# A change to a kernel

A Trainium2 kernel in raw Bass. Each change is traced through the code before it is run; then its result is given, and at the end why.

## The inputs

From the reference program:

~~~python
D_MODEL = 1024
BATCH = 1
SEQ = 256
DEPTH = 1
DEC_BATCH = 1
DEC_SEQ = 1024
PAST_LEN = 128
H_RET = 4
DK_RET = 128
DV_RET = 128
RET_CHUNK = 128
H_HG = 4
DK_HG = 128
DV_HG = 128
HG_CHUNK = 64
N_EXPERTS = 16
CAPACITY_FACTOR = 2
D_EXPERT = 2048
ROPE_BASE = 10000.0
NORM_EPS = 1e-6
RET_QK = H_RET * DK_RET
RET_V = H_RET * DV_RET
HG_K = H_HG * DK_HG
HG_V = H_HG * DV_HG
COL_SIZES = [RET_QK, RET_QK, RET_V, RET_V, HG_K, HG_V, HG_K, HG_K, HG_V, D_MODEL, D_MODEL]
D_IN = int(sum(COL_SIZES))
kernel_name = "hybrid_bidir_retention_hgrn2_ec_moe"
_drawn_inputs = setup_inputs
def setup_inputs(seed: int = 0) -> dict:
    key = jax.random.key(seed)
    ks = jax.random.split(key, 24)
    nrm = lambda k, shape, scale: jax.random.normal(k, shape, jnp.float32) * scale
    gain = lambda k, shape: 1.0 + 0.01 * jax.random.normal(k, shape, jnp.float32)
    L, D = DEPTH, D_MODEL
    return {
        "x_prompt": nrm(ks[0], (BATCH, SEQ, D), 1.0),
        "x_sample": nrm(ks[1], (DEC_BATCH, DEC_SEQ, D), 1.0),
        "c_prompt": nrm(ks[2], (BATCH, D), 1.0),
        "c_sample": nrm(ks[3], (DEC_BATCH, D), 1.0),
        "w_ada": nrm(ks[4], (L, D, 6 * D), 0.5 * D ** -0.5),
        "b_ada": nrm(ks[5], (L, 6 * D), 0.01),
        "g_pre1": gain(ks[6], (L, D)),
        "g_post1": gain(ks[7], (L, D)),
        "w_in": nrm(ks[8], (L, D, D_IN), D ** -0.5),
        "gn_ret": gain(ks[9], (L, RET_V)),
        "gn_hg": gain(ks[10], (L, HG_V)),
        "lb_logits": nrm(ks[11], (L + 1, HG_K), 0.5),
        "w_br_ret": nrm(ks[12], (L, RET_V, D), RET_V ** -0.5),
        "w_br_hg": nrm(ks[13], (L, HG_V, D), HG_V ** -0.5),
        "w_out": nrm(ks[14], (L, D, D), D ** -0.5),
        "g_pre2": gain(ks[15], (L, D)),
        "g_post2": gain(ks[16], (L, D)),
        "w_router": nrm(ks[17], (L, D, N_EXPERTS), D ** -0.5),
        "w_gate": nrm(ks[18], (L, N_EXPERTS, D, D_EXPERT), D ** -0.5),
        "w_up": nrm(ks[19], (L, N_EXPERTS, D, D_EXPERT), D ** -0.5),
        "w_down": nrm(ks[20], (L, N_EXPERTS, D_EXPERT, D), D_EXPERT ** -0.5),
    }
def setup_inputs(seed=0):
    import zlib
    import numpy as np
    out = dict(_drawn_inputs(seed))
    spreads = {}
    factors = {'g_pre1': 2.843,
     'g_post1': 3.163,
     'gn_ret': 6.272,
     'gn_hg': 5.029,
     'g_pre2': 2.682,
     'g_post2': 8.0}
    for name, (base, spread) in spreads.items():
        noise = np.random.default_rng([zlib.crc32(name.encode()), seed]).standard_normal(out[name].shape)
        drawn = base * np.exp(spread * noise) if base else spread * noise
        out[name] = __import__('jax').numpy.asarray(drawn.astype(out[name].dtype))
    for name, factor in factors.items():
        out[name] = (out[name] * factor).astype(out[name].dtype)
    return out
~~~

## The kernel

This version passes the check below. Parts that the changes do not touch are left out, as marked.

~~~python
from contextlib import ExitStack
import numpy as np
import concourse.bass as bass
from concourse import mybir
F32 = mybir.dt.float32
F32R = mybir.dt.float32r
U32 = mybir.dt.uint32
U8 = mybir.dt.uint8
ALU = mybir.AluOpType
ACT = mybir.ActivationFunctionType
AX_X = mybir.AxisListType.X
P = 128
D = 1024
KC = D // P
SEQS = (256, 1024)
NTOK = sum(SEQS)
NT = NTOK // P
TILE_GROUP = [1 if t < SEQS[1] // P else 0 for t in range(NT)]
NS_T = SEQS[1] // P
FIRST_TILE = [TILE_GROUP.index(g) for g in range(2)]
LAST_TILE = [NT - 1 - TILE_GROUP[::-1].index(g) for g in range(2)]
# ... lines 22 to 25 left out
EPS = 1e-6
HIGH_BITS = 0xFFFFF000
LOG_FORGET_MIN = -20.0
NE = 16
DE = 2048
CAPS = tuple(2 * s // NE for s in SEQS)
# ... lines 32 to 34 left out
FB_N = DE // 512
NBLK = NE * FB_N
# ... lines 37 to 71 left out
def ada_rows(pe, out, c_pad, w, i):
    for x in range(2):
        k = 2 * i + x
        for g in range(4):
            mm = pe.matmul(out[32 * g:32 * g + 32, 0:D // 4], c_pad[:, k], w[:, x, g * (D // 4):(g + 1) * (D // 4)],
                           start=(k == 0), stop=(k == KC - 1), tile_position=(0, 32 * g))
    return mm
def phase_modulation(nc, t):
    with ExitStack() as ctx:
        sb = lambda n, s, d=F32: ctx.enter_context(nc.sbuf_tensor(n, s, d))
# ... lines 82 to 86 left out
        PARTS = 5
        NJ = PARTS * PER
        QW = D // 4
# ... lines 90 to 92 left out
        x_sb = sb("x_sb", [P, NT, D])
# ... lines 94 to 97 left out
        w_ring = sb("w_ring", [P, NW, 2, D])
        bias = sb("bias", [P, PARTS, QW])
# ... lines 100 to 108 left out
        s_c, s_bias, s_small, s_masks = sem("c"), sem("bias"), sem("small"), sem("masks")
# ... lines 110 to 112 left out
        s_cols, s_ss, s_var, s_rstd, s_xn = sem("cols"), sem("ss"), sem("var"), sem("rstd"), sem("xn")
# ... lines 114 to 121 left out
        def evacuate(eng, u):
            tl, hf = divmod(u, 2)
            g = TILE_GROUP[tl]
            eng.wait_ge(s_xt, u + 1)
            for c in range(4):
# ... lines 127 to 129 left out
                if u % 2 == 0:
                    ins = eng.activation(dst, src, ACT.Identity, scale=a, bias=b)
                else:
                    ins = eng.tensor_scalar(dst, src, a, b, ALU.mult, ALU.add)
# ... lines 134 to 139 left out
        def _(sp):
# ... lines 141 to 147 left out
            def load_x(i):
                g = TILE_GROUP[2 * i]
# ... lines 150 to 245 left out
        def _(act):
            with nc.allow_non_contiguous_dma(reason="vectors into columns, once"):
# ... lines 248 to 257 left out
                for r in range(2):
                    act.dma_start(bias[r:P:32], t.b_ada[0][0:PARTS * D].rearrange("(v g x) -> g v x", g=4, x=QW)).then_inc(s_bias, 16)
# ... lines 260 to 262 left out
            def squares(i):
                act.wait_ge(s_x[i], 16)
                for tl in (2 * i, 2 * i + 1):
                    act.drain()
                    act.activation(square[:, 0:D], x_sb[:, tl], ACT.Square,
                                   accum_out=ssum[:, tl:tl + 1]).then_inc(s_ss, 1)
            def root(i):
                act.wait_ge(s_var, i + 1)
                act.activation(ssum[:, 2 * i:2 * i + 2], ssum[:, 2 * i:2 * i + 2], ACT.Sqrt).then_inc(s_rstd, 1)
# ... lines 272 to 281 left out
            root(0)
            squares(1)
            root(1)
            act.wait_ge(s_cols, 1)
            for tl in range(NT):
# ... lines 287 to 291 left out
                if tl in (1, 3, 5):
                    root(tl // 2 + 2)
# ... lines 294 to 300 left out
        def _(pool):
            pool.memset(c_pad[:], 0.0)
            pool.memset(bias[:], 0.0)
# ... lines 304 to 312 left out
        def _(dve):
            def head_columns():
                dve.wait_ge(s_lb, 2)
                dve.tensor_copy(t.head_cols[:, :, 0], lb_low[:])
                dve.tensor_scalar(t.head_cols[:, :, 1], lb_low[:], -1.0, 1.0, ALU.mult, ALU.add)
                dve.tensor_copy(t.head_cols[:, :, 2], gn_cols[:, 0])
                dve.tensor_copy(t.head_cols[:, :, 3], gn_cols[:, 1])
            def rows(v):
                dve.wait_ge(s_mod, PER * (v + 1))
                dve.tensor_tensor(mod[:, v], ps_mod[v][:, 0:QW], bias[:, v], ALU.add).then_inc(s_modsb, 1)
            def scale_shift(n, scale, shift):
                dve.wait_ge(s_col, n + 1)
                for r in range(2):
# ... lines 326 to 328 left out
                    dve.scalar_tensor_tensor(out=scale[:, :, r].rearrange("p (g h) -> p g h", h=2), in0=sc, scalar=1.0,
                                             in1=pre_cols[:, n].rearrange("p (g h) -> p g h", h=2),
                                             op0=ALU.add, op1=ALU.mult)
# ... lines 332 to 336 left out
            def variance(i):
                v = ssum[:, 2 * i:2 * i + 2]
                dve.wait_ge(s_ss, 2 * i + 2)
                dve.tensor_scalar(v, v, 1.0 / D, EPS, ALU.mult, ALU.add)
                dve.drain()
                dve.reciprocal(v, v).then_inc(s_var, 1)
# ... lines 343 to 388 left out
def phase_heads(nc, t):
    with ExitStack() as ctx:
        sb = lambda n, s, d=F32: ctx.enter_context(nc.sbuf_tensor(n, s, d))
# ... lines 392 to 402 left out
        qT = sb("qT", [P, NTOK])
        val = sb("val", [P, NT, P])
        fac = sb("fac", [P, 2, 2, NTOK])
# ... lines 406 to 413 left out
        rqkT = sb("rqkT", [P, 2, NTOK])
# ... lines 415 to 418 left out
        keys_of = [v[:, 0:2 * NTOK].rearrange("p (m n) -> p m n", m=2) for v in pair[::-1]]
# ... lines 420 to 441 left out
        s_prob, s_state, s_y = sem("prob"), sem("state"), sem("y")
# ... lines 443 to 553 left out
        def tensor(pe):
# ... lines 555 to 653 left out
            def outputs(n, mixer, pr, values, qd, st):
                for g in range(3):
# ... lines 656 to 669 left out
                    mm.then_inc(s_y, 1)
# ... lines 671 to 741 left out
        def scalar(act):
# ... lines 743 to 747 left out
            def forget(n, d, b):
# ... lines 749 to 752 left out
                act.activation(keys_of[n % 2][:, d, o:o + m], bank_a(u)[:, 0:m], ACT.Sigmoid, scale=-1.0).then_inc(s_aact, 1)
            def log_forget(n, d):
# ... lines 755 to 757 left out
                act.activation(logfs[n % 2][:, d, :, 1:129], tiles(fac[:, 0, d]), ACT.Ln,
                               scale=t.head_cols[:, n, 1:2], bias=t.head_cols[:, n, 0:1]).then_inc(s_ln, 1)
# ... lines 760 to 782 left out
            def exps(n, i):
# ... lines 784 to 793 left out
                elif kind == "leaf":
                    near, far = (queries, keys) if x == 0 else (keys, queries)
                    act.activation(far, near, ACT.Exp, scale=-1.0)
# ... lines 797 to 811 left out
            def ret_keys(n, p):
                if p == 0:
                    act.wait_ge(s_in, 16 * (n + 2))
                for x in range(2):
                    act.wait_ge(s_rot, n * NT + 2 * p + x + 1)
                    for d in range(2):
                        act.activation(rk_dec[:, d, 2 * p + x], qk[:, x, 1], ACT.Identity,
                                       scale=ret_c[:, 384 + d:385 + d]).then_inc(s_kd, 1)
# ... lines 820 to 824 left out
            def copy_outputs(n, mixer):
                for g in range(3):
                    o, m = TGRP[g]
                    act.wait_ge(s_y, 6 * n + 3 * mixer + g + 1)
                    act.activation(ysb[:, mixer, o:o + m], tiles(bank_s(n, SU_Y[mixer] + g)[:, 0:m * P]),
                                   ACT.Copy).then_inc(s_ycopy, 1)
            def root(n, mixer):
                act.wait_ge(s_rec, 2 * n + mixer + 1)
                act.activation(rstd[:, mixer], rstd[:, mixer], ACT.Sqrt).then_inc(s_sqrt, 1)
            act.sem_inc(s_high, 3)
            for n in range(HEADS):
# ... lines 836 to 898 left out
                root(n, 0)
                root(n, 1)
# ... lines 901 to 907 left out
        def gpsimd(pool):
            for n in range(HEADS):
                for tl in range(NT):
# ... lines 911 to 918 left out
                    pool.tensor_tensor(o[:, :, 1], ms[:, :, 0], mc[:, :, 1], ALU.add).then_inc(s_rot, 1)
        def vector(dve):
# ... lines 921 to 930 left out
            def scan(n, d):
# ... lines 932 to 936 left out
                for tl in range(NT):
                    row = logfs[n % 2][:, d, tl, 1:129]
                    dve.tensor_tensor_scan(row, ones[:], row, 0.0, ALU.mult, ALU.add)
# ... lines 940 to 997 left out
            def mask(n, i):
# ... lines 999 to 1002 left out
                if kind == "leaf":
# ... lines 1004 to 1006 left out
                    else:
# ... lines 1008 to 1010 left out
                        dve.tensor_tensor(diag[:], diag[:], tv, ALU.add)
# ... lines 1012 to 1020 left out
            def rotate(n, p, x):
# ... lines 1022 to 1028 left out
                place = tl - FIRST_TILE[TILE_GROUP[tl]]
                for k in range(2):
                    ins = dve.tensor_tensor(m12[:, k].rearrange("p (a x) -> p a x", a=4),
                                            bank_a(u)[:, 256 * x:256 * (x + 1)].rearrange("p (a x) -> p a x", a=4),
                                            rot[:, place, k].unsqueeze(1).to_broadcast([P, 4, 64]), ALU.mult)
# ... lines 1034 to 1037 left out
            def chain(n, su0, st, decay, between={}):
                for k in range(4):
# ... lines 1040 to 1043 left out
                    for x, tl in enumerate(part):
# ... lines 1045 to 1048 left out
                        else:
                            dve.scalar_tensor_tensor(out=st[:, d, to], in0=st[:, d, tl], scalar=decay(d, tl),
                                                     in1=src, op0=ALU.mult, op1=ALU.add)
# ... lines 1052 to 1071 left out
            def moments(n, mixer):
# ... lines 1073 to 1082 left out
                if mixer == 0:
                    dve.tensor_tensor(r, mv[:, 0, :, 0], mv[:, 0, :, 0], ALU.mult)
                    dve.drain()
                    dve.scalar_tensor_tensor(out=r, in0=r, scalar=EPS, in1=mv[:, 0, :, 1],
                                             op0=ALU.add, op1=ALU.add)
                else:
                    dve.tensor_scalar(r, mv[:, 1, :, 1], EPS, None, ALU.add)
                dve.drain()
                dve.reciprocal(r, r).then_inc(s_rec, 1)
# ... lines 1092 to 1199 left out
def place(nc, at, *specs):
    with ExitStack() as s:
        if at > 0:
            s.enter_context(nc.sbuf_tensor(f"gap_{specs[0][0]}", [P, int(256 * at)], F32))
        return [s.enter_context(nc.sbuf_tensor(n, shape, kind)) for n, shape, kind in specs]
def phase_branch_gates(nc, t):
    sem = lambda n: t.stack.enter_context(nc.semaphore("z_" + n))
# ... lines 1207 to 1209 left out
    sig, = place(nc, 191.5, ("sig", [P, 3, NTOK], F32))
    yT_high, w_br_first = place(nc, 144.5, ("yT_high", [P, 2, HEADS, SEQS[1]], F32R), ("w_br_first", [P, 2, HEADS, P], F32R))
    yT_low, w_br_low = place(nc, 104, ("yT_low", [P, 2, HEADS, SEQS[1]], F32R), ("w_br_low", [P, 2, 2, HEADS, P], F32R))
# ... lines 1213 to 1302 left out
def weight_pieces():
    order = []
    for b in range(NBLK + 1):
        if b < NBLK:
# ... lines 1307 to 1310 left out
PIECES_W = weight_pieces()
NPW = len(PIECES_W)
RAW = 10
SPLIT = 4
def load_piece(sp, t, s):
    kind, b, i = PIECES_W[s]
    e, fb = divmod(b, FB_N)
    slot = t.ring[:, s % RAW]
# ... lines 1319 to 1322 left out
    for h, src in enumerate(halves):
        dst = slot[:, h * 1024:(h + 1) * 1024].rearrange("p (c f) -> p c f", c=src.shape[1])
        sp.dma_start(dst, src).then_inc(t.s_ring[s % RAW], 16)
def phase_tail(nc, t):
    CS, CP = CAPS[1], CAPS[0]
    NSAMPLE = SEQS[1]
    NPROMPT = SEQS[0]
    HALF = NSAMPLE // 2
# ... lines 1331 to 1335 left out
    PER, QW = 4, D // 4
    sem = lambda n: t.stack.enter_context(nc.semaphore("t_" + n))
    bank = t.bank
    mergedS, part, w_out_raw = place(nc, 0, ("mergedS", [P, KC, NSAMPLE], F32), ("part", [P, 2, 2, 512], F32),
                                     ("w_out_raw", [P, KC, D], F32))
    _, mergedP, w_out_low, gate = place(nc, 0, ("merged_place", [P, KC, NSAMPLE], F32), ("mergedP", [P, KC, NPROMPT], F32),
                                        ("w_out_low", [P, KC, D], F32R), ("gate1", [P, 2, D], F32))
    w_br_high, sig = place(nc, 80, ("w_br_high", [P, 2, 2, HEADS, P], F32R), ("sig_g", [P, NR, 2, 512], F32))
    yT_low, yT_high, w_br_first, w_br_low = t.yT_low, t.yT_high, t.w_br_first, t.w_br_low
    w_out_high_7, = place(nc, 100, ("w_out_high_7", [P, D], F32R))
    w_r, = place(nc, 144, ("w_r", [P, KC, NE], F32))
    w_out_high_0, = place(nc, 176.5, ("w_out_high", [P, KC - 1, D], F32R))
    w_out_high = [w_out_high_0[:, c] for c in range(KC - 1)] + [w_out_high_7[:]]
    yp_raw, _, wp_raw_01 = place(nc, 0, ("yp_raw", [P, 2, HEADS, NPROMPT], F32), ("yp_place", [P, 2048], F32),
                                 ("wp_raw_01", [P, 2, 2, HEADS, P], F32))
    yp_low, yp_high, wp_low_01, wp_high_01 = place(
        nc, 0, ("yp_low", [P, 2, HEADS, NPROMPT], F32R), ("yp_high", [P, 2, HEADS, NPROMPT], F32R),
        ("wp_low_01", [P, 2, 2, HEADS, P], F32R), ("wp_high_01", [P, 2, 2, HEADS, P], F32R))
    m_high, junk, zero, part_p = place(nc, 80, ("m_high", [P, 2, KC, P], F32R), ("junk", [P, D], F32), ("zero", [P, D], F32),
                                       ("part_p", [P, 2, 512], F32))
    x, x1, normed, m_low = place(nc, 104, ("x_r", [P, 3, D], F32), ("x1_r", [P, 3, D], F32), ("normed", [P, 2, D], F32),
                                 ("m_low", [P, 2, KC, P], F32R))
    wp_high_3, _, wp_high_2 = place(nc, 104, ("wp_high_3", [P, 2, HEADS, P], F32R), ("x_place", [P, D], F32),
                                    ("wp_high_2", [P, 2, HEADS, P], F32R))
    h2T, w_a, sig_p, ss, var, std = place(
        nc, 144.5, ("h2T", [P, 2, KC, P], F32), ("w_ada_a", [P, 2, D], F32), ("sig_p", [P, 2, 512], F32),
        ("ss_r", [P, 2, NT, 2], F32), ("var_r", [P, 2, NT], F32), ("std_r", [P, 2, NT], F32))
    (lg_s, lg_p, mx_s, mx_p, aff_p, best_s, best_p, found_s, found_p, foundf_s, foundf_p, flip, quarter, four, four_ident,
     cols_s, cols_p, first, place_s, c_pad, bias, post, row) = place(
        nc, 165,
        ("lg_s", [P, QT, 2, NE], F32), ("lg_p", [P, 2, NE], F32), ("mx_s", [P, NS_T], F32), ("mx_p", [P, 2], F32),
        ("aff_p", [NE, NPROMPT], F32), ("best_s", [2 * NE, CS], F32), ("best_p", [NE, CP], F32),
        ("found_s", [2 * NE, CS], U32), ("found_p", [NE, CP], U32), ("foundf_s", [2 * NE, CS], F32),
        ("foundf_p", [NE, CP], F32), ("flip", [P, P], F32), ("quarter", [P, 1], F32), ("four", [P, 2, NE], F32),
        ("four_ident", [CP, P], F32), ("cols_s", [P, 2, 2 * NE], F32), ("cols_p", [CP, 2, NE], F32),
        ("first", [P, NE], F32), ("place_s", [P, NE], F32), ("c_pad_c", [P, KC, 32], F32),
        ("bias_c", [P, QW], F32), ("post_c", [P, QW], F32), ("row_c", [P, QW], F32))
    aff_s, = place(nc, 204.5, ("aff_s", [2 * NE, HALF], F32))
    wp_raw_23, = place(nc, 152.5, ("wp_raw_23", [P, 2, 2, HEADS, P], F32))
    wp_low_23, = place(nc, 152.5, ("wp_low_23", [P, 2, 2, HEADS, P], F32R))
    wp_raw = [wp_raw_01[:, 0], wp_raw_01[:, 1], wp_raw_23[:, 0], wp_raw_23[:, 1]]
    wp_low = [wp_low_01[:, 0], wp_low_01[:, 1], wp_low_23[:, 0], wp_low_23[:, 1]]
    wp_high = [wp_high_01[:, 0], wp_high_01[:, 1], wp_high_2[:], wp_high_3[:]]
    rows_s, rows_q, xs_low, xs_high, we_high_2, we_low_2, we_high_3, we_low_3, we_low_1 = place(
        nc, 80, ("rows_s", [CS, D], F32), ("rows_q", [P, D], F32), ("xs_low", [P, 2, KC, CS], F32R),
        ("xs_high", [P, 2, KC, CS], F32R), ("we_high_2", [P, 2048], F32R), ("we_low_2", [P, 2048], F32R),
        ("we_high_3", [P, 2048], F32R), ("we_low_3", [P, 2048], F32R), ("we_low_1", [P, 2048], F32R))
    gate2, xp, silu_p, hid_p, hT_high, hT_low, hT_p, out_s, out_p, tick = place(
        nc, 144.5, ("gate2", [P, 2, D], F32), ("xp", [P, 2, KC, CP], F32), ("silu_p", [P, P], F32), ("hid_p", [P, P], F32),
        ("hidT_high", [P, 4, CS], F32R), ("hidT_low", [P, 4, CS], F32R), ("hidT_p", [P, 4, CP], F32),
        ("out_s", [CS, D], F32), ("out_p", [P, 256], F32), ("tick", [1, 2], F32))
    we_high_0, we_low_0, we_high_1, xs, silu_s, hid_s = place(
        nc, 176.5, ("we_high_0", [P, 2048], F32R), ("we_low_0", [P, 2048], F32R), ("we_high_1", [P, 2048], F32R),
        ("xs", [P, 4, CS], F32), ("silu_s", [CS, 512], F32), ("hid_s", [CS, 512], F32))
    w_high = [we_high_0, we_high_1, we_high_2, we_high_3]
# ... lines 1391 to 1396 stand in the diff
    ps_aff, ps_is, ps_ip = bank[7], bank[3], bank[0]
    ps_yp, ps_p, ps_g, ps_u, ps_h, ps_x = bank[0], bank[1], bank[2], bank[3], bank[4], bank[7]
    ps_y = [bank[5], bank[6]]
    def pair(tl):
        return ps[tl % 2 if tl < NS_T else (tl + 1) % 2]
    s_mm, s_free, s_part, s_add = (sem(n) for n in ("mm", "free", "part", "add"))
    s_wo, s_wohigh, s_wolow = sem("wo"), sem("wohigh"), sem("wolow")
    s_ylow, s_bhigh, s_blow = t.s_ylow, t.s_bhigh, t.s_blow
    s_sig = [sem(f"sig{i}") for i in range(NR)]
    s_next = sem("next")
    names = ("mhigh", "mlow", "o", "ss", "var", "std", "scaled", "gated", "x1", "ss2", "var2", "std2", "n", "t", "ta", "tv", "l",
             "sm", "exp", "aff", "at", "zero", "st", "split",
             "smp", "expp", "affp", "atp", "pad", "rows", "m", "mc", "gate", "gstore", "flip",
             "f", "it", "icols", "ib", "fp", "itp", "icolsp", "ibp", "idxs", "idxp", "idxq", "first",
             "yp", "yphigh", "yplow", "wphigh", "wplow", "pm", "pp", "padd", "ph", "pl", "cleared")
    s = {n: sem("r" + n) for n in names}
    s_x = [sem(f"xin{i}") for i in range(3)]
    s_x1d, s_nd = [sem(f"x1d{i}") for i in range(3)], [sem(f"nd{i}") for i in range(2)]
    s_wa = sem("wa")
    s_wp = [sem(f"wp{i}") for i in range(NWP)]
    s_sigp = [sem(f"sigp{i}") for i in range(2)]
    spare = list(t.head_sems)
    again = lambda n: spare.pop()
    s_high, s_low, s_used = again("high"), again("low"), again("used")
    s_pg, s_pd = again("pg"), again("pd")
    s_silu, s_silup, s_hid, s_hidp = again("silu"), again("silup"), again("hid"), again("hidp")
    s_ht, s_hth, s_htl, s_htp = again("ht"), again("hth"), again("htl"), again("htp")
    s_xt, s_xev, s_xh, s_xl = again("xt"), again("xev"), again("xh"), again("xl")
    s_rows, s_rows_first = again("erows"), again("erows_first")
# ... lines 1426 to 1431 stand in the diff
    first_d = {b: k for k, (kind, b, i) in enumerate(PIECES_W) if kind == "d" and i == 0}
    first_gu = {b: k for k, (kind, b, i) in enumerate(PIECES_W) if kind == "gu" and i == 0}
    def piece_split(k):
        return (s_plow, 1) if k == 3 else (s_low, k + 1 if k < 3 else k)
    def x_round(b):
        return b // FB_N + 1, b % FB_N - 1
    def has_x(b):
        return b < NBLK and b % FB_N >= 1 and b // FB_N + 1 < NE
    def rows(tl):
        g = TILE_GROUP[tl]
        o = (tl - FIRST_TILE[g]) * P
        return xin[g][o:o + P]
    def sync(sp):
        def load_sig(u):
            if u >= NR:
# ... lines 1447 to 1473 left out
        def load_prompt_sig(n):
            if n >= 2:
                sp.wait_ge(s["pp"], n - 1)
            sp.dma_start(sig_p[:, n % 2].rearrange("p (z n) -> p z n", z=2), t.sig_dram[n][:, :, NSAMPLE:NTOK]).then_inc(s_sigp[n % 2], 16)
# ... lines 1478 to 1489 left out
        sp.dma_start(gate[:], t.gates_dram[0].unsqueeze(0).to_broadcast([P, 2, D])).then_inc(s_next, 16)
# ... lines 1491 to 1495 left out
        for tl in range(3):
            load_rows(tl)
        sp.wait_ge(s["zero"], 1)
        sp.dma_start(t.moe_dram.rearrange("(t p) d -> p t d", p=P),
                     zero[:].unsqueeze(1).to_broadcast([P, NT, D])).then_inc(s["st"], 16)
# ... lines 1501 to 1504 left out
        for r in range(2):
            sp.dma_start(bias[r:P:32], t.b_ada[0][5 * D:6 * D].rearrange("(g x) -> g x", x=QW)).then_inc(s["rows"], 16)
            sp.dma_start(post[r:P:32], t.g_post2[0].rearrange("(g x) -> g x", x=QW)).then_inc(s["rows"], 16)
        for tl in range(NS_T - 1):
# ... lines 1509 to 1512 left out
            if tl == 4:
                sp.wait_ge(s["mhigh"], NS_T)
                sp.wait_ge(s["mlow"], NS_T)
                for m in range(2):
                    sp.dma_start(yp_raw[:, m], t.yT_dram[m].rearrange("h p n -> p h n")[:, :, NSAMPLE:NTOK]).then_inc(s["yp"], 16)
# ... lines 1518 to 1535 left out
        for tl in range(NS_T, NT):
# ... lines 1537 to 1551 left out
        for j in range(5, 9):
            load_piece(sp, t, j)
        sp.wait_ge(s["gated"], 1)
        sp.wait_ge(s["scaled"], NT)
        load_piece(sp, t, 9)
        store_tile(NS_T + 1)
        store_normed(NS_T + 1)
        sp.wait_ge(s["gstore"], 32)
        sp.wait_ge(s["st"], 16)
        sp.wait_ge(s["l"], NT)
        sp.dma_start(gate2[:], t.gates_dram[1].unsqueeze(0).to_broadcast([P, 2, D])).then_inc(s_last, 16)
        for k in range(RAW, NPW):
            kind, b, i = PIECES_W[k - RAW]
            sp.wait_ge(s_pg if kind == "gu" else s_pd, b + 1)
            load_piece(sp, t, k)
        sp.wait_ge(s_pg, NBLK)
# ... lines 1568 to 1574 stand in the diff
            pool.wait_ge(s_part, u + 1)
            pool.tensor_tensor(mergedS[:, n, b * 512:(b + 1) * 512], part[:, u % 2, 0], part[:, u % 2, 1],
                               ALU.add).then_inc(s_add, 1)
        def residual(tl):
            pool.wait_ge(s["scaled"], tl + 1)
            if tl >= NS_T:
                gated(tl)
            pool.wait_ge(s_x[tl % 3], 16 * (tl // 3 + 1))
            pool.tensor_tensor(x1[:, tl % 3], x1[:, tl % 3], x[:, tl % 3], ALU.add).then_inc(s["x1"], 1)
        def gated(tl):
            pool.wait_ge(s["scaled"], tl + 1)
            pool.tensor_tensor(x1[:, tl % 3], x1[:, tl % 3], gate[:, TILE_GROUP[tl]], ALU.mult)
            pool.drain()
            pool.sem_inc(s["gated"], 1)
        def prompt_merge(n):
            pool.wait_ge(s["pp"], n + 1)
            pool.tensor_tensor(mergedP[:, n], part_p[:, n % 2, 0:NPROMPT], part_p[:, n % 2, NPROMPT:2 * NPROMPT],
                               ALU.add).then_inc(s["padd"], 1)
# ... lines 1593 to 1596 left out
        pool.memset(bias[:], 0.0)
# ... lines 1598 to 1601 left out
        for tl in range(NS_T - 1):
# ... lines 1603 to 1625 left out
        pool.tensor_tensor(row[:], row[:], bias[:], ALU.add)
# ... lines 1627 to 1630 left out
        def take_waits():
            pool.tensor_tensor(tick[:, 1:2], tick[:, 0:1], tick[:, 0:1], ALU.add)
            pool.drain()
        def gather(rows, idx, e, done, source=t.xn_dram):
            pool.indirect_dma_start(out=rows[:], out_offset=None, in_=source,
                                    in_offset=bass.IndirectOffsetOnAxis(ap=idx[:, e:e + 1], axis=0)).then_inc(done, 16)
# ... lines 1637 to 1645 left out
        gather(rows_s, t.idx_s, 0, s_rows_first, t.xn_dram[0:NSAMPLE])
        for k in range(2):
            pool.wait_ge(s_nd[k], 16 * len(range(k, NT, 2)))
        pool.wait_ge(s_high, 4)
        pool.tensor_tensor(w_low[3][:], t.ring[:, 3], w_high[3][:], ALU.subtract).then_inc(s_plow, 1)
        pool.wait_ge(s["idxp"], 1)
        gather(rows_p, t.idx_p, 0, s_rows)
        pool.wait_ge(s["idxq"], 1)
        pool.memset(tick[:], 0.0)
        pool.drain()
        gather_both(1)
        for e in range(NE):
            if e + 2 < NE:
                gather_both(e + 2)
            pool.wait_ge(s_oprompt, e + 1)
# ... lines 1661 to 1673 stand in the diff
        def merge(u):
            n, b = divmod(u, 2)
            o = b * 512
            if u >= 2:
                pe.wait_ge(s_free, u - 1)
            if b == 0:
                pe.wait_ge(s_blow, n + 1)
            for z in range(2):
                if n == 0:
                    pe.wait_ge(s_ylow, 2 * b + z + 1)
                wh = w_br_first if n == 0 else w_br_high[:, n % 2]
                for c in range(HEADS):
                    mm = split_products(pe, ps[u % 2][z][:], wh[:, z, c], w_br_low[:, n % 2, z, c],
                                        yT_high[:, 1 - z, c, o:o + 512], yT_low[:, 1 - z, c, o:o + 512],
                                        c == 0, c == HEADS - 1)
            mm.then_inc(s_mm, 1)
        def out_part(tl, hf, c0=0, c1=KC):
# ... lines 1691 to 1713 left out
        def route(tl):
            pe.wait_ge(s["ta"], tl + 1)
            pe.wait_ge(s["tv"], tl + 1)
            for c in range(KC):
                mm = pe.matmul(ps_l[:, tl * NE:(tl + 1) * NE], h2T[:, tl % 2, c], w_r[:, c], start=(c == 0), stop=(c == KC - 1))
# ... lines 1719 to 1765 left out
        for k in range(QT):
            mm = pe.transpose(ps_aff[0:2 * NE, k * P:(k + 1) * P], lg_s[:, k].rearrange("p h e -> p (h e)"), t.ident[:])
# ... lines 1768 to 1786 left out
        pe.transpose(ps_is[:, 0:2 * NE], best_s[:], t.ident[0:2 * NE, 0:2 * NE])
        pe.transpose(ps_is[:, 2 * NE:4 * NE], foundf_s[:], t.ident[0:2 * NE, 0:2 * NE]).then_inc(s["it"], 1)
        pe.wait_ge(s["flip"], 32)
        pe.wait_ge(s["icols"], 1)
        for k in range(2):
            mm = pe.matmul(ps_is[:, (4 + k) * NE:(5 + k) * NE], flip[:], cols_s[:, k, NE:2 * NE], start=True, stop=True)
# ... lines 1793 to 1845 left out
        def gate_up_prompt(b):
# ... lines 1847 to 1851 left out
            for c in range(KC):
                k0 = first_gu[b] + c // 2
                w = t.ring[:, k0 % RAW].rearrange("p (m c f) -> p m c f", m=2, c=2)
# ... lines 1855 to 1858 left out
        def down_prompt(b):
# ... lines 1860 to 1863 left out
            for k in range(4):
                w = t.ring[:, (first_d[b] + k // 2) % RAW, (k % 2) * 1024:(k % 2 + 1) * 1024]
# ... lines 1866 to 1870 left out
        def down(b, i):
            k0 = first_d[b] + i
            begin, end = b % FB_N == 0, b % FB_N == FB_N - 1
            if i == 0:
                pe.wait_ge(s_htl, b + 1)
                if begin and b >= FB_N:
                    pe.wait_ge(s_oact, b // FB_N)
                    pe.wait_ge(s_odve, b // FB_N)
# ... lines 1879 to 1892 left out
        for k in range(2):
            mm = pe.transpose(ps_ip[0:NE, k * P:(k + 1) * P], lg_p[:, k], t.ident[:])
# ... lines 1895 to 1900 left out
        pe.transpose(ps_ip[0:CP, 256:256 + NE], best_p[:], t.ident[0:NE, 0:NE])
        pe.transpose(ps_ip[0:CP, 256 + NE:256 + 2 * NE], foundf_p[:], t.ident[0:NE, 0:NE]).then_inc(s["itp"], 1)
        keep_busy(bank[5], 10)
        pe.wait_ge(s["icolsp"], 1)
        for k in range(2):
            mm = pe.matmul(ps_ip[:, 384 + k * NE:384 + (k + 1) * NE], four_ident[:], cols_p[:, k], start=True, stop=True)
# ... lines 1907 to 1919 left out
        for b in range(2, NBLK + 1):
            if b < NBLK:
# ... lines 1922 to 1926 left out
            if b < NBLK:
# ... lines 1928 to 1933 left out
    def scalar(act):
# ... lines 1935 to 1956 left out
        def squares(tl):
            act.wait_ge(s["o"], tl + 1)
            for hf in range(2):
                ins = act.activation(junk[:, hf * 512:(hf + 1) * 512], pair(tl)[hf][:], ACT.Square,
                                     accum_out=ss[:, 0, tl, hf:hf + 1])
            ins.then_inc(s["ss"], 1)
        def root(tl):
            act.wait_ge(s["var"], tl + 1)
            act.activation(std[:, 0, tl:tl + 1], var[:, 0, tl:tl + 1], ACT.Sqrt).then_inc(s["std"], 1)
        def scaled(tl):
# ... lines 1967 to 1969 left out
            for hf in range(2):
                sl = slice(hf * 512, (hf + 1) * 512)
                ins = act.activation(x1[:, tl % 3, sl], pair(tl)[hf][:], ACT.Identity, scale=std[:, 0, tl:tl + 1])
            ins.then_inc(s["scaled"], 1)
        def norm_squares(tl):
            act.wait_ge(s["x1"], tl + 1)
            act.drain()
            act.activation(junk[:], x1[:, tl % 3], ACT.Square, accum_out=ss[:, 1, tl, 0:1]).then_inc(s["ss2"], 1)
        def norm_rows(tl):
            act.wait_ge(s["var2"], tl + 1)
            act.activation(std[:, 1, tl:tl + 1], var[:, 1, tl:tl + 1], ACT.Sqrt)
# ... lines 1981 to 1984 left out
            act.activation(normed[:, tl % 2], x1[:, tl % 3], ACT.Identity, scale=std[:, 1, tl:tl + 1]).then_inc(s["n"], 1)
# ... lines 1986 to 1988 left out
        def modulate(tl, hf=0):
            act.wait_ge(s["t"], 2 * tl + 1 + hf)
            g = TILE_GROUP[tl]
            if tl >= 2:
                act.wait_ge(s["l"], tl - 1)
            for c in range(4):
                ins = act.activation(h2T[:, tl % 2, 4 * hf + c], ps_t[hf][:, c * P:(c + 1) * P], ACT.Identity,
                                     scale=t.scale2[:, 4 * hf + c, g:g + 1], bias=t.shift2[:, 4 * hf + c, g:g + 1])
# ... lines 1997 to 2020 left out
        for k in range(NS_T):
            act.drain()
            squares(k)
            root(k)
# ... lines 2025 to 2058 left out
        root(NS_T)
# ... lines 2060 to 2064 left out
        root(NS_T + 1)
        def piece_high(k):
            act.wait_ge(t.s_ring[k % RAW], 32 * (k // RAW + 1))
            if k >= SPLIT:
                act.wait_ge(s_used, k - SPLIT + 1)
            act.activation(w_high[k % SPLIT][:], t.ring[:, k % RAW], ACT.Copy).then_inc(s_high, 1)
# ... lines 2071 to 2077 left out
        def give(e):
            act.wait_ge(s_used, first_d[FB_N * e + FB_N - 1] + 2)
            if e >= 1:
                act.wait_ge(s_stored, e)
            act.activation(out_s[:, 0:512], ps_y[0][:], ACT.Identity, scale=t.gate_s[:, e:e + 1]).then_inc(s_oact, 1)
# ... lines 2083 to 2096 left out
        for b in range(NBLK + 1):
# ... lines 2098 to 2104 left out
            if b + 1 < NBLK:
# ... lines 2106 to 2109 left out
            if b < NBLK:
                act.wait_ge(s_used, first_gu[b] + 4)
                act.activation(silu_s[:], ps_g[:], ACT.Silu).then_inc(s_silu, 1)
            if 1 <= b and b + 1 < NBLK:
                piece_high(first_gu[b + 1] + 1)
            if b == 0:
                piece_high(first_gu[1] + 3)
                piece_high(first_d[0])
                piece_high(first_d[0] + 1)
            if b < NBLK:
                act.wait_ge(s_pg, b + 1)
                act.activation(silu_p[:], ps_p[:, 0:P], ACT.Silu).then_inc(s_silup, 1)
            if 1 <= b and b + 1 < NBLK:
                piece_high(first_gu[b + 1] + 2)
            if b >= 1 and b % FB_N == 0:
# ... lines 2125 to 2130 stand in the diff
            dve.tensor_tensor(w_br_low[:, o % 2], t.w_br[:, o % 2], w_br_high[:, o % 2], ALU.subtract).then_inc(s_blow, 1)
        def out_weights_low(c, done):
            dve.wait_ge(s_wohigh, done)
            dve.tensor_tensor(w_out_low[:, c], w_out_raw[:, c], w_out_high[c], ALU.subtract).then_inc(s_wolow, 1)
        def parts(u):
            dve.wait_ge(s_mm, u + 1)
            dve.wait_ge(s_sig[u % NR], 16 * (u // NR + 1))
            if u >= 2:
                dve.wait_ge(s_add, u - 1)
            for z in range(2):
                ins = dve.tensor_tensor(part[:, u % 2, z], sig[:, u % NR, z], ps[u % 2][z][:], ALU.mult)
            ins.then_inc(s_free, 1)
            dve.drain()
            dve.sem_inc(s_part, 1)
        def low(tl):
# ... lines 2146 to 2148 left out
        def variance(k, tl):
            v = var[:, k, tl:tl + 1]
            dve.wait_ge(s["ss" if k == 0 else "ss2"], tl + 1)
            if k == 0:
                dve.tensor_tensor(v, ss[:, 0, tl, 0:1], ss[:, 0, tl, 1:2], ALU.add)
                dve.drain()
            dve.tensor_scalar(v, v if k == 0 else ss[:, 1, tl, 0:1], 1.0 / D, EPS, ALU.mult, ALU.add)
            dve.drain()
            dve.reciprocal(v, v).then_inc(s["var" if k == 0 else "var2"], 1)
        def scaled(tl):
# ... lines 2159 to 2162 left out
            for hf in range(2):
                sl = slice(hf * 512, (hf + 1) * 512)
                dve.scalar_tensor_tensor(out=x1[:, tl % 3, sl], in0=pair(tl)[hf][:],
                                         scalar=std[:, 0, tl:tl + 1], in1=gate[:, TILE_GROUP[tl], sl],
# ... lines 2167 to 2169 left out
        def modulate(tl):
            dve.wait_ge(s["t"], 2 * tl + 2)
            g = TILE_GROUP[tl]
            if tl >= 2:
                dve.wait_ge(s["l"], tl - 1)
            for c in range(4):
                ins = dve.tensor_scalar(h2T[:, tl % 2, 4 + c], ps_t[1][:, c * P:(c + 1) * P],
                                        t.scale2[:, 4 + c, g:g + 1], t.shift2[:, 4 + c, g:g + 1], ALU.mult, ALU.add)
# ... lines 2178 to 2187 left out
        def centre(lg, lp, mx, n, done):
            dve.tensor_reduce(mx[:], lp, AX_X, ALU.max)
            dve.drain()
            dve.tensor_tensor(lg, lp, mx[:].unsqueeze(2).to_broadcast([P, n, NE]), ALU.subtract).then_inc(done, 1)
# ... lines 2192 to 2198 left out
        def sample_share():
            dve.wait_ge(s["exp"], 1)
            e = lg_s[:].rearrange("p k h e -> p (k h) e")
            dve.tensor_reduce(mx_s[:], e, AX_X, ALU.add)
            dve.drain()
            dve.reciprocal(mx_s[:], mx_s[:])
            dve.drain()
            dve.tensor_tensor(e, e, mx_s[:].unsqueeze(2).to_broadcast([P, NS_T, NE]), ALU.mult).then_inc(s["aff"], 1)
        def prompt_share():
            dve.wait_ge(s["expp"], 1)
            dve.tensor_reduce(mx_p[:], lg_p[:], AX_X, ALU.add)
            dve.drain()
            dve.reciprocal(mx_p[:], mx_p[:])
            dve.drain()
            dve.tensor_tensor(lg_p[:], lg_p[:], mx_p[:].unsqueeze(2).to_broadcast([P, 2, NE]), ALU.mult).then_inc(s["affp"], 1)
# ... lines 2214 to 2255 left out
        centre(lg_s[:].rearrange("p k h e -> p h k e"),
               ps_l[:, 0:NS_T * NE].rearrange("p (h k e) -> p h k e", h=2, e=NE), mx_s, NS_T, s["sm"])
        sample_share()
        dve.wait_ge(s["at"], 1)
        dve.tensor_copy(aff_s[:], ps_aff[0:2 * NE, 0:HALF])
# ... lines 2261 to 2273 left out
        dve.tensor_copy(cols_s[:], ps_is[:, 0:4 * NE].rearrange("p (k r) -> p k r", k=2)).then_inc(s["icols"], 1)
        variance(1, NS_T)
        dve.wait_ge(s["ib"], 1)
        a, b = cols_s[:, 0, 0:NE], ps_is[:, 4 * NE:5 * NE]
        a_at, b_at = cols_s[:, 1, 0:NE], ps_is[:, 5 * NE:6 * NE]
        dve.tensor_tensor(first[:], a, b, ALU.is_ge)
        dve.tensor_tensor(place_s[:], a_at, b_at, ALU.subtract)
        dve.tensor_tensor(t.gate_s[:, 0:NE], a, b, ALU.max)
        dve.drain()
        dve.tensor_scalar(place_s[:], place_s[:], float(-HALF), None, ALU.add)
# ... lines 2284 to 2286 left out
        dve.tensor_tensor(place_s[:], place_s[:], b_at, ALU.add)
        dve.drain()
        dve.tensor_scalar(t.idx_s[:], place_s[:], float(HALF), None, ALU.add).then_inc(s["idxs"], 1)
# ... lines 2290 to 2293 left out
        dve.tensor_tensor(x1[:, last], x1[:, last], x[:, last], ALU.add).then_inc(s["x1"], 1)
        def piece_low(k):
            dve.wait_ge(s_high, k + 1)
            dve.tensor_tensor(w_low[k % SPLIT][:], t.ring[:, k % RAW], w_high[k % SPLIT][:], ALU.subtract).then_inc(s_low, 1)
# ... lines 2298 to 2302 left out
        def x_rows(e, r):
# ... lines 2304 to 2313 left out
            dve.tensor_tensor(dst, dst, b, ALU.add).then_inc(s_xev, 1)
# ... lines 2315 to 2319 left out
        def give(e):
            dve.wait_ge(s_pd, FB_N * (e + 1))
            if e >= 1:
                dve.wait_ge(s_stored, e)
            dve.tensor_scalar(out_p[:], ps_yp[:, 0:256], t.gate_q[:, e:e + 1], None, ALU.mult).then_inc(s_oprompt, 1)
            dve.wait_ge(s_used, first_d[FB_N * e + FB_N - 1] + 2)
            dve.tensor_scalar(out_s[:, 512:D], ps_y[1][:], t.gate_s[:, e:e + 1], None, ALU.mult).then_inc(s_odve, 1)
# ... lines 2327 to 2331 left out
        centre(lg_p[:], ps_l[:, NS_T * NE:NT * NE].rearrange("p (k e) -> p k e", e=NE), mx_p, 2, s["smp"])
# ... lines 2333 to 2341 left out
        dve.tensor_copy(aff_p[:], ps_ip[0:NE, 0:NPROMPT])
# ... lines 2343 to 2345 left out
        dve.tensor_scalar(foundf_p[:], found_p[:], float(NSAMPLE), None, ALU.add)
# ... lines 2347 to 2350 left out
        dve.tensor_copy(cols_p[:], ps_ip[0:CP, 256:256 + 2 * NE].rearrange("p (k r) -> p k r", k=2)).then_inc(s["icolsp"], 1)
# ... lines 2352 to 2354 left out
        dve.tensor_tensor(hid_s[:], silu_s[:], ps_u[:], ALU.mult).then_inc(s_hid, 1)
        dve.wait_ge(s["ibp"], 1)
        dve.wait_ge(s["flip"], 32)
        dve.tensor_copy(four[:], ps_ip[:, 384:384 + 2 * NE].rearrange("p (k n) -> p k n", k=2))
        dve.drain()
        dve.tensor_copy(t.gate_q[:], four[:, 0])
        dve.tensor_scalar(four[:, 1], four[:, 1], 4.0, quarter[:], ALU.mult, ALU.add)
        dve.drain()
        dve.tensor_copy(t.idx_q[:], four[:, 1]).then_inc(s["idxq"], 1)
        for b in range(NBLK + 1):
            if b >= 2:
                piece_low(first_d[b - 1])
                piece_low(first_d[b - 1] + 1)
            if b >= 1:
                hidden_low(b - 1)
# ... lines 2370 to 2375 stand in the diff
                x_rows(0, 2)
                for k in range(2):
                    piece_low(first_d[0] + k)
            if 1 <= b and b + 1 < NBLK:
                piece_low(first_gu[b + 1])
            if 1 <= b < NBLK:
                dve.wait_ge(s_silu, b + 1)
                dve.tensor_tensor(hid_s[:], silu_s[:], ps_u[:], ALU.mult).then_inc(s_hid, 1)
            if 1 <= b and b + 1 < NBLK:
                piece_low(first_gu[b + 1] + 1)
            if b < NBLK:
                dve.wait_ge(s_silup, b + 1)
                dve.tensor_tensor(hid_p[:], silu_p[:], ps_p[:, P:2 * P], ALU.mult).then_inc(s_hidp, 1)
            if 1 <= b and b + 1 < NBLK:
                piece_low(first_gu[b + 1] + 2)
            if b >= 1 and b % FB_N == 0:
# ... lines 2392 to 2417 stand in the diff
        def _(pool):
            for tl in POOL_TILES:
                pool.wait_ge(t.s_ring[tl], loaded[tl])
                pool.tensor_tensor(gated[:, tl], moe[:, tl], gate[:, TILE_GROUP[tl]], ALU.mult).then_inc(s_gated, 1)
        @block.scalar
        def _(act):
# ... lines 2424 to 2436 stand in the diff
                if tl not in POOL_TILES:
                    dve.wait_ge(t.s_ring[tl], loaded[tl])
                    dve.tensor_tensor(gated[:, tl], moe[:, tl], gate[:, TILE_GROUP[tl]], ALU.mult)
            def variance(tl):
                v = ss[:, tl:tl + 1]
                dve.wait_ge(s_ss, tl + 1)
                dve.tensor_scalar(v, v, 1.0 / D, EPS, ALU.mult, ALU.add)
                dve.drain()
                dve.reciprocal(v, v).then_inc(s_var, 1)
            def total(tl):
                if tl in POOL_TILES:
                    dve.wait_ge(s_gated, POOL_TILES.index(tl) + 1)
                dve.wait_ge(s_std, tl + 1)
                dve.scalar_tensor_tensor(out=x1[:, tl], in0=gated[:, tl], scalar=ss[:, tl:tl + 1],
# ... lines 2451 to 2458 stand in the diff
                total(tl)
def run_block(nc, first, second=None, third=None):
    phases = [p for p in (first, second, third) if p is not None]
    with nc.Block() as block:
        @block.sync
        def _(sp):
            for sync, gpsimd, tensor, scalar, vector in phases:
                sync(sp)
        @block.gpsimd
        def _(pool):
            for sync, gpsimd, tensor, scalar, vector in phases:
                gpsimd(pool)
        @block.tensor
        def _(pe):
            for sync, gpsimd, tensor, scalar, vector in phases:
# ... lines 2474 to 2484 left out
def build_program(nc, ins, outs):
# ... lines 2486 to 2495 left out
    t.gates_dram = scratch("gates_dram", (2, 2, D))
    t.yT_dram = scratch("yT_dram", (2, HEADS, P, NTOK))
    t.sig_dram = scratch("sig_dram", (KC, P, 2, NTOK))
    t.x1_dram = scratch("x1_dram", (NTOK, D))
    t.xn_dram = scratch("xn_dram", (NTOK, D))
    t.moe_dram = scratch("moe_dram", (NTOK, D))
    t.w_gate_v, t.w_up_v = (w[0].rearrange("e (c p) (b f) -> e b p c f", p=P, f=512) for w in (t.w_gate, t.w_up))
    t.w_down_v = t.w_down[0].rearrange("e (b k p) d -> e b p k d", p=P, k=4)
    with ExitStack() as ctx:
        t.stack = ctx
        sb = lambda n, s, d=F32: ctx.enter_context(nc.sbuf_tensor(n, s, d))
# ... lines 2507 to 2511 left out
        t.gate_s, t.gate_q = sb("gate_s", [CAPS[1], NE]), sb("gate_q", [P, NE])
        t.idx_s, t.idx_p, t.idx_q = sb("idx_s", [CAPS[1], NE], U32), sb("idx_p", [CAPS[0], NE], U32), sb("idx_q", [P, NE], U32)
        t.s_ring = [ctx.enter_context(nc.semaphore(f"ring{i}")) for i in range(RAW)]
        t.ring, = place(nc, 0, ("ring", [P, RAW, 2048], F32))
        t.x1_sb = t.ring[:, 4:9].rearrange("p s (a d) -> p (s a) d", d=D)
        with ExitStack() as mix:
            t.h_high = mix.enter_context(nc.sbuf_tensor("h_high", [P, KC, NTOK], F32R))
            with nc.sbuf_tensor("hT", [P, KC, NTOK], F32) as t.hT:
                pass
            t.h_low = mix.enter_context(nc.sbuf_tensor("h_low", [P, KC, NTOK], F32R))
# ... lines 2522 to 2526 left out
            t.w_zv = t.w_in[0][:, ZA:ZA + 2 * D].rearrange("(c p) (z o x) -> z o p c x", p=P, z=2, o=KC)
            with ExitStack() as heads:
                hsb = lambda n, s, d=F32: heads.enter_context(nc.sbuf_tensor(n, s, d))
                with nc.sbuf_tensor("square", [P, D], F32) as t.square:
# ... lines 2531 to 2551 left out
def kernel(**inputs):
# ... lines 2553 to 2562 left out
    for name, s in (("y_prompt", SEQS[0]), ("y_sample", SEQS[1])):
        outs[name] = nc.dram_tensor("out_" + name, (1, s, D), F32, kind="ExternalOutput").ap()
    build_program(nc, ins, outs)
    r = _run(nc, [arrays], core_ids=[0])
    return tuple(r.results[0]["out_" + name] for name in ("y_prompt", "y_sample"))
~~~

## The check

Each version is built for the chip and then run in the instruction-level simulator with its race detector on. The run must end, and the outputs must be finite and agree with the reference within bounds. A version can fail by a data race, a semaphore race, a deadlock, NaN or inf, wrong values, a read of memory that it has not written, or a refusal by the build. The simulator fills memory that was never written with NaN and refuses most reads of bytes that still belong to an earlier tile. The race detector takes semaphore waits and drains, with what follows from them, as order. Queue order serves between TensorE's matmuls and transposes, except in the row-tile case below; on another engine it does not order a compute instruction's write after an earlier compute instruction's read, whatever the distance. It also counts as data races, when nothing orders them, two engines on one PSUM bank and 32-partition quadrant, reads included; two matmuls from different row tiles of one tiling mode into one bank and quadrant; and two Pool instructions in which different Q7 cores both read or both write the same 16 partitions, the cores being counted from each operand's start partition. A wait on an engine's compute instruction covers its earlier compute instructions. Most reads of SBUF or PSUM bytes last written under another tensor's name are refused, padding included.

## Change 1, to the kernel above

~~~diff
--- before.py
+++ after.py
@@ -1391,6 +1391,10 @@
     w_low = [we_low_0, we_low_1, we_low_2, we_low_3]
     rows_p = rows_q[0:CP]
     t.gate2 = gate2
+    moe_s, square_p = place(nc, 80, ("moe_s", [P, NS_T, D], F32), ("square_p", [P, D], F32))
+    ss_p, eps_p = place(nc, 170, ("ss_p", [P, 2], F32), ("eps_p", [P, 1], F32))
+    gated_p, = place(nc, 184.5, ("gated_p", [P, 2, D], F32))
+    moe_p = t.ring[:, 9].rearrange("p (a d) -> p a d", d=D)
     ps = [bank[0:2], bank[2:4]]
     ps_t = bank[4:6]
     ps_l, ps_m = bank[6], bank[7]
@@ -1426,6 +1430,7 @@
     s_plow = again("plow")
     s_oact, s_odve, s_oprompt = again("oact"), again("odve"), again("oprompt")
     s_eadd, s_stored, s_last = again("eadd"), again("stored"), again("last")
+    s_lastp, s_moep, s_stdp = again("lastp"), again("moep"), again("stdp")
     w_out_v = t.w_out[0].rearrange("(c p) n -> c p n", p=P)
     w_ada = t.w_ada[0][:, 5 * D:6 * D].rearrange("(p i k) n -> i p k n", i=PER, k=2)
     xin = [t.x_prompt[0], t.x_sample[0]]
@@ -1568,7 +1573,11 @@
         for k in range(3):
             sp.wait_ge(s_x1d[k], 16 * len(range(k, NT, 3)))
         sp.dma_start(t.x1_sb, t.x1_dram.rearrange("(t p) d -> p t d", p=P)).then_inc(s_last, 16)
-        sp.wait_ge(s_last, 32)
+        sp.wait_ge(s_lastp, 16)
+        sp.dma_start(moe_p, t.moe_dram[NSAMPLE:NTOK].rearrange("(t p) d -> p t d", p=P)).then_inc(s_moep, 16)
+        sp.wait_ge(s_stored, NE)
+        for tl in range(NS_T):
+            sp.dma_start(moe_s[:, tl], t.moe_dram[tl * P:(tl + 1) * P]).then_inc(t.s_ring[tl], 16)
     def gpsimd(pool):
         def merge(u):
             n, b = divmod(u, 2)
@@ -1661,13 +1670,17 @@
             take_waits()
             pool.indirect_dma_start(out=t.moe_dram.rearrange("n (q d) -> (n q) d", q=4),
                                     out_offset=bass.IndirectOffsetOnAxis(ap=t.idx_q[:, e:e + 1], axis=0),
-                                    in_=out_p[:], in_offset=None, compute_op=ALU.add).then_inc(s_eadd, 16)
+                                    in_=out_p[:], in_offset=None, compute_op=ALU.add).then_inc(s_eadd if e + 1 < NE else s_lastp, 16)
             pool.wait_ge(s_oact, e + 1)
             pool.wait_ge(s_odve, e + 1)
             take_waits()
             pool.indirect_dma_start(out=t.moe_dram, out_offset=bass.IndirectOffsetOnAxis(ap=t.idx_s[:, e:e + 1], axis=0),
                                     in_=out_s[:], in_offset=None, compute_op=ALU.add).then_inc(s_eadd, 16)
-            pool.wait_ge(s_eadd, 32 * (e + 1))
+            if e + 1 < NE:
+                pool.wait_ge(s_eadd, 32 * (e + 1))
+            else:
+                pool.wait_ge(s_eadd, 32 * e + 16)
+                pool.wait_ge(s_lastp, 16)
             take_waits()
             pool.sem_inc(s_stored, 1)
     def tensor(pe):
@@ -2125,6 +2138,12 @@
                 give(b // FB_N - 1)
             if 1 <= b and b + 1 < NBLK:
                 piece_high(first_gu[b + 1] + 3)
+        act.wait_ge(s_odve, NE)
+        act.wait_ge(s_moep, 16)
+        for k in range(2):
+            act.activation(square_p[:], moe_p[:, k], ACT.Square, accum_out=ss_p[:, k:k + 1])
+            act.drain()
+        act.activation(ss_p[:], ss_p[:], ACT.Sqrt, scale=1.0 / D, bias=eps_p[:]).then_inc(s_stdp, 1)
     def vector(dve):
         def branch_low(o):
             dve.wait_ge(s_bhigh, o + 1)
@@ -2370,6 +2389,8 @@
             if has_x(b):
                 x_rows(*x_round(b))
                 x_low(*x_round(b))
+            if b == NBLK:
+                dve.memset(eps_p[:], EPS)
             if b == 0:
                 for k in range(1, 4):
                     piece_low(first_gu[1] + k)
@@ -2392,26 +2413,36 @@
                 give(b // FB_N - 1)
             if 1 <= b and b + 1 < NBLK:
                 piece_low(first_gu[b + 1] + 3)
+        dve.wait_ge(s_oact, NE)
+        dve.wait_ge(s_last, 32)
+        dve.wait_ge(s_moep, 16)
+        for k in range(2):
+            dve.tensor_tensor(gated_p[:, k], moe_p[:, k], gate2[:, TILE_GROUP[NS_T]], ALU.mult)
+        dve.wait_ge(s_stdp, 1)
+        dve.reciprocal(ss_p[:], ss_p[:])
+        dve.drain()
+        for k in range(2):
+            y = t.x1_sb[:, NS_T + k]
+            dve.scalar_tensor_tensor(out=y, in0=gated_p[:, k], scalar=ss_p[:, k:k + 1], in1=y, op0=ALU.mult, op1=ALU.add)
     return sync, gpsimd, tensor, scalar, vector
 def phase_output(nc, t):
     with ExitStack() as ctx:
         sem = lambda n: ctx.enter_context(nc.semaphore("o_" + n))
-        moe, junk, ss = place(nc, 80, ("moe", [P, NT, D], F32), ("junk_o", [P, D], F32), ("ss_o", [P, NT], F32))
-        gated, = place(nc, 152.5, ("gated", [P, NT, D], F32))
+        moe, junk, ss = place(nc, 80, ("moe", [P, NS_T, D], F32), ("junk_o", [P, D], F32), ("ss_o", [P, NS_T], F32))
+        gated, = place(nc, 152.5, ("gated", [P, NS_T, D], F32))
         x1, gate = t.x1_sb, t.gate2
         s_ss, s_var, s_std, s_gated, s_y, s_st = (sem(n) for n in ("ss", "var", "std", "gated", "y", "st"))
-        loaded = [32 * len([s for s in range(NPW) if s % RAW == k]) + 16 for k in range(NT)]
+        loaded = [32 * len([s for s in range(NPW) if s % RAW == k]) + 16 for k in range(NS_T)]
         outs = [t.y_prompt[0], t.y_sample[0]]
         POOL_TILES = (1, 4, 7)
         block = ctx.enter_context(nc.Block())
         @block.sync
         def _(sp):
-            for tl in range(NT):
-                sp.dma_start(moe[:, tl], t.moe_dram[tl * P:(tl + 1) * P]).then_inc(t.s_ring[tl], 16)
-            for tl in range(NT):
+            for tl in (8, 9) + tuple(range(NS_T)):
                 g = TILE_GROUP[tl]
                 o = (tl - FIRST_TILE[g]) * P
-                sp.wait_ge(s_y, tl + 1)
+                if tl < NS_T:
+                    sp.wait_ge(s_y, tl + 1)
                 sp.dma_start(outs[g][o:o + P], x1[:, tl]).then_inc(s_st, 16)
             sp.wait_ge(s_st, 16 * NT)
         @block.gpsimd
@@ -2424,13 +2455,13 @@
             def root(tl):
                 act.wait_ge(s_var, tl + 1)
                 act.activation(ss[:, tl:tl + 1], ss[:, tl:tl + 1], ACT.Sqrt).then_inc(s_std, 1)
-            for tl in range(NT):
+            for tl in range(NS_T):
                 act.wait_ge(t.s_ring[tl], loaded[tl])
                 act.drain()
                 act.activation(junk[:], moe[:, tl], ACT.Square, accum_out=ss[:, tl:tl + 1]).then_inc(s_ss, 1)
                 if tl >= 1:
                     root(tl - 1)
-            root(NT - 1)
+            root(NS_T - 1)
         @block.vector
         def _(dve):
             def product(tl):
@@ -2451,8 +2482,8 @@
                                          in1=x1[:, tl], op0=ALU.mult, op1=ALU.add).then_inc(s_y, 1)
             product(0)
             variance(0)
-            for tl in range(NT):
-                if tl + 1 < NT:
+            for tl in range(NS_T):
+                if tl + 1 < NS_T:
                     product(tl + 1)
                     variance(tl + 1)
                 dve.drain()
~~~

### Trace

1. The hunks, in order.
   - Names: `moe_s` [P, 8, 1024] and `square_p` are placed at 80 KiB, `ss_p` and `eps_p` at 170, `gated_p` at 184.5. `moe_p` is a view of `t.ring[:, 9]`.
   - Semaphores: `s_lastp, s_moep, s_stdp` are popped from `spare`.
   - `sync`: the wait `s_last` 32 goes. A wait on `s_lastp`, the load of `moe_p`, a wait on `s_stored` for NE, and eight loads of `moe_s` on `t.s_ring[0..7]` come in.
   - `gpsimd`: the last prompt scatter increments `s_lastp`, and the closing wait is split.
   - `scalar` tail: two squares of `moe_p`, then a root with bias `eps_p`.
   - `vector`: a memset of `eps_p` at `b == NBLK`, then a tail that finishes the two prompt tiles in `t.x1_sb`.
   - `phase_output`: `moe`, `ss` and `gated` shrink to NS_T tiles, the loads of `moe` are removed, and the stores start with tiles 8 and 9 without `s_y`.

2. Placement. CS = 128 and CP = 32. From 80: `rows_s` 80-84, `rows_q` 84-88, `xs_low` 88-96, `xs_high` 96-104, `we_high_2` 104-112, `we_low_2` 112-120. So `moe_s` (32 KiB, 80-112) covers the first five and `square_p` (112-116) covers half of `we_low_2`. `gated_p` (184.5-192.5) lies exactly on `we_low_0`. `ss_p` and `eps_p` at 170 lie inside the routing list that starts at 165, near `cols_p`. `gate2` ends at 152.5 and is untouched. All ends lie below the existing 206.5, so space is not in question.

3. Does `moe_p` overwrite a weight still in use? The left-out `weight_pieces` has four `gu` and two `d` pieces per block, by the uses `first_gu[b] + 3` and `first_d[b] + 1`. That is 384 pieces over 64 blocks, if nothing else is listed. The load waits for `s_lastp` 16, set by the scatter of e = 15. Pool issues that after `pool.wait_ge(s_oprompt, e + 1)`, and `give(15)` on the vector engine follows `dve.wait_ge(s_pd, FB_N * (e + 1))`, which is 64. So `down_prompt(63)` is past. `sp` itself waited `s_pg` for NBLK, the same rule that frees a `gu` slot in the refill loop. Slot 9 and the slots 4 to 8 of `x1_sb` do not overlap. Piece 379 is the last in slot 9. The suspicion closes.

4. Is the prompt part of `moe_dram` complete when read? For e = 0..14, Pool waits `s_eadd` for 32*(e+1), so 480 after e = 14, before the scatter of e = 15. The last prompt scatter adds 16 to `s_lastp`; the Trainium skill's DMA page says that the full 16 means the data has landed. Thus all prompt adds have landed.
   The sample scatter of e = 15 may be in flight during this read. Its `idx_s` names rows below 1024, but its operand is `out=t.moe_dram`, the whole tensor. Whether the detector counts the whole operand or the rows named is not shown. The existing pair of scatters for one e already overlaps in that operand without a wait, so it stays a possibility only.

5. Pool's last trip: `s_eadd` reaches 480 + 16 = 496, which is `32 * e + 16` with e = 15. `s_lastp` has 16. Then `take_waits()` and `pool.sem_inc(s_stored, 1)` bring `s_stored` to 16 = NE. Both `give` functions wait for at most `s_stored` 15, so nothing loops back. No deadlock here.

6. `moe_s` loads follow `sp.wait_ge(s_stored, NE)`. Pool's increment follows `s_oact` 16 and `s_odve` 16, and each `give(15)` waits `s_used` for `first_d[63] + 2`, that is all 384 pieces. So the tensor engine has finished with `we_high_2` and the `xs` buffers. The loads of moe rows see completed sample adds through `s_eadd` 496. The `t.s_ring` waits of the piece copies were all met before this, since each split piece precedes its `s_used`. The extra 16 matches `loaded[k]`, which still adds 16. Closed.

7. Scalar tail. `act.wait_ge(s_odve, NE)` follows `give(15)` on the vector engine, which comes after the memset of `eps_p` in the same trip (64 % 4 = 0). A wait on an engine's compute instruction covers its earlier compute instructions, so `eps_p` is written before it is read. `square_p` is rewritten for k = 1 after `act.drain()`, and the second drain precedes the root on `ss_p`. The bias is a legal [P, 1] pointer. `cols_p` and its neighbours were consumed in the routing, before `s["ibp"]` and `s["idxq"]`, long before. Closed.

8. Vector tail. `gated_p` over `we_low_0` is written after its own `s_used` wait in `give(15)`. `s_last` 32 covers `gate2` and `x1_sb`, which share that semaphore, so only the total counts. `s_moep` 16 covers `moe_p`. The reciprocal and both `gated_p` writes are followed by `dve.drain()` before the two fused adds. The arithmetic is 1/sqrt(sum/D + EPS), as before. The result is left in `t.x1_sb[:, 8]` and `[:, 9]`, with no semaphore; the store in the next block relies on the end of the `Block`, whose code is not printed.

9. Names across the block boundary. `x1` is `t.x1_sb`, the ring itself, and `gate` is `t.gate2`; both carry the names under which they were written. And `moe`? The new line in `phase_output` is `moe, junk, ss = place(nc, 80, ("moe", [P, NS_T, D], F32), ...)`. The place function enters a fresh `nc.sbuf_tensor` with the name `moe`. The only lines that filled it, `sp.dma_start(moe[:, tl], ...)`, are removed. The data now goes to `sp.dma_start(moe_s[:, tl], ...)`, a tensor allocated in `phase_tail` as `moe_s`. The diff adds no `t.moe_s`, and no line hands it over.
   The bytes coincide: both are at 80 KiB with the same shape. The semaphore counts coincide too: `act.wait_ge(t.s_ring[tl], loaded[tl])` is met by the `moe_s` loads. Then `act.activation(junk[:], moe[:, tl], ACT.Square, ...)` reads tile 0 through `moe`, whose bytes were last written under `moe_s`. The check refuses such a read. The vector's `product(0)` and, for tiles 1, 4 and 7, Pool's product read `moe` the same way.

10. Could anything in `phase_output` have written `moe` first? `junk` starts at 80 + 32 = 112, `gated` is at 152.5-184.5, and nothing else printed in the block writes at 80. The diff shows the only loads removed. The values themselves would be right, so this is not a matter of wrong numbers.

11. Remaining places. `range(NS_T)` loops in `root`, `product` and `variance` agree with `ss` of 8 columns. `s_st` counts ten stores, 16 * NT = 160, still correct. The store waits `s_y` for tl + 1, with y produced in tile order 0 to 7. Closed.

12. Weighing. The whole-operand overlap of step 4 is possible and would come earlier, but it rests on how an indirect scatter's footprint is counted. The read in step 9 is certain on every schedule: the first access of `moe` in the output block meets bytes last written as `moe_s`. The forecast is a refused read of another tensor's data.

Verdict before the run: it reads memory that it has not written, or goes out of bounds (chance of passing: 4 in 100).

### Result

The version read memory that it had not written, or went out of bounds.

~~~text
RuntimeError: Attempt to read data for sbuf tensor moe (id: 182) accessed memory that's potentially conflicting with
  - moe_s (line 1204, 
~~~

## Trying a fix

Step 9 found this fault. The message's `moe` (id: 182) is the output block's fresh allocation; `moe_s`, with line 1204, is the phase_tail tensor that owns the bytes. The message is cut after 1204. The repair hands over `moe_s` and keeps only a placeholder for its space.

~~~diff
--- before.py
+++ after.py
@@ -1396,4 +1396,5 @@
     gated_p, = place(nc, 184.5, ("gated_p", [P, 2, D], F32))
     moe_p = t.ring[:, 9].rearrange("p (a d) -> p a d", d=D)
+    t.moe_s = moe_s
     ps = [bank[0:2], bank[2:4]]
     ps_t = bank[4:6]
@@ -2429,7 +2430,7 @@
     with ExitStack() as ctx:
         sem = lambda n: ctx.enter_context(nc.semaphore("o_" + n))
-        moe, junk, ss = place(nc, 80, ("moe", [P, NS_T, D], F32), ("junk_o", [P, D], F32), ("ss_o", [P, NS_T], F32))
+        _, junk, ss = place(nc, 80, ("moe_place", [P, NS_T, D], F32), ("junk_o", [P, D], F32), ("ss_o", [P, NS_T], F32))
         gated, = place(nc, 152.5, ("gated", [P, NS_T, D], F32))
-        x1, gate = t.x1_sb, t.gate2
+        moe, x1, gate = t.moe_s, t.x1_sb, t.gate2
         s_ss, s_var, s_std, s_gated, s_y, s_st = (sem(n) for n in ("ss", "var", "std", "gated", "y", "st"))
         loaded = [32 * len([s for s in range(NPW) if s % RAW == k]) + 16 for k in range(NS_T)]
~~~

Every output read of the sample rows now uses the tensor that the eight loads wrote, as `t.gate2` already does. Addresses, space and counts stay the same, and `moe_place` is never accessed. The open risk is a hidden second fault: the `moe_p` load may count as racing with the last sample scatter, whose operand is all of `t.moe_dram`. The first run reached the output block, so a pass is more likely than not. Chance of passing: 77 in 100.

The patched version passed the check.

The run confirms the cause: with writer and readers sharing `t.moe_s`, the check passes (not run on a chip). Bytes, loads and waits are as in the failing version, so the patch only quiets the check while the program does the same. It adds no order and gives up no overlap or part of the change. The feared race of the `moe_p` load with the last sample scatter did not show. The printed lines show no other place to mend.

## Why change 1 failed

The rule that decides is the check's own: "Most reads of SBUF or PSUM bytes last written under another tensor's name are refused". Equal addresses and shapes do not help. Before the change the output block both allocated `moe` and loaded it, so writer and readers shared the name.

On a chip the bytes coincide and `loaded[tl]` waits for the loads, so by the code this fault is the checker's objection only; not run.

The trace in hindsight. Step 9 decided it, and it holds. Step 12's doubt about overlapping scatter operands was not the first failure, and the patched version passes with those lines unchanged, which settles it for the check. Step 3's "Piece 379 is the last in slot 9" holds on a recount: 379 % 10 = 9, and the next piece of that slot would be 389, beyond the last piece 383, given the left-out piece count. Steps 3 and 6 rest on the left-out `weight_pieces`, and step 8 on the unprinted end of the `Block`.

To carry over. When a load moves to an earlier phase while its readers stay in a later one, check that the readers use the same tensor, or a view of it, since most reads of SBUF or PSUM bytes last written under another tensor's name are refused here.
